# A change to a kernel

A Trainium2 kernel in raw Bass. Each change is traced through the code before it is run; then its result is given, and at the end why.

## The inputs

From the reference program:

~~~python
D_MODEL = 1024
BATCH = 1
SEQ = 1024
DEPTH = 2
POOL_WINDOWS = (2, 4, 8, 16)
N_POOL_GROUPS = 4
POOL_GROUP = D_MODEL // N_POOL_GROUPS
HEAD_DIM = 64
N_HEADS = D_MODEL // HEAD_DIM
N_KV_HEADS = 4
GROUP_SIZE = N_HEADS // N_KV_HEADS
N_BRANCH = 3
CMP_LEN = 32
CMP_STRIDE = 16
CMP_HIDDEN = 4 * HEAD_DIM
SLC_LEN = 64
N_SEL = 4
WINDOW = 256
Q_BLOCK = 128
FORCED_SCORE = 1.0e4
N_BUCKETS = 32
MAX_DISTANCE = 128
D_FF = (7 * D_MODEL) // 2
N_EXPERTS = 8
TOP_K = 2
EPS = 1e-6
NEG = -1e30
TINY = 1e-30
kernel_name = "yoco_pool_nsa_moe_hybrid"
_drawn_inputs = setup_inputs
def setup_inputs(seed: int = 0) -> dict:
    key = jax.random.key(seed)
    ks = iter(jax.random.split(key, 32))
    f32 = jnp.float32
    def nrm(shape, fan_in):
        return jax.random.normal(next(ks), shape, f32) * (fan_in ** -0.5)
    def gain(shape):
        return 1.0 + 0.05 * jax.random.normal(next(ks), shape, f32)
    n_a = DEPTH // 2
    n_b = DEPTH - n_a
    n_dense = (DEPTH + 1) // 2
    n_moe = DEPTH // 2
    HD = N_HEADS * HEAD_DIM
    return {
        "x": jax.random.normal(next(ks), (BATCH, SEQ, D_MODEL), f32),
        "rel_bias": 0.5 * jax.random.normal(next(ks), (N_BUCKETS, N_HEADS), f32),
        "norm_mix": gain((DEPTH, D_MODEL)),
        "norm_ffn": gain((DEPTH, D_MODEL)),
        "pool_w": nrm((n_a, N_POOL_GROUPS, POOL_GROUP, POOL_GROUP), POOL_GROUP),
        "pool_scale": gain((n_a, D_MODEL)),
        "norm_kv": gain((D_MODEL,)),
        "w_kv": nrm((D_MODEL, 2 * N_BRANCH * N_KV_HEADS * HEAD_DIM), D_MODEL),
        "g_k": gain((N_BRANCH, HEAD_DIM)),
        "cmp_pos": 0.1 * jax.random.normal(next(ks), (2, CMP_LEN, HEAD_DIM), f32),
        "cmp_w1": nrm((2, CMP_LEN * HEAD_DIM, CMP_HIDDEN), CMP_LEN * HEAD_DIM),
        "cmp_w2": nrm((2, CMP_HIDDEN, HEAD_DIM), CMP_HIDDEN),
        "w_qg": nrm((n_b, D_MODEL, HD + N_BRANCH * N_HEADS), D_MODEL),
        "g_q": gain((n_b, HEAD_DIM)),
        "w_o": nrm((n_b, HD, D_MODEL), HD),
        "ffn_wg": nrm((n_dense, D_MODEL, D_FF), D_MODEL),
        "ffn_wu": nrm((n_dense, D_MODEL, D_FF), D_MODEL),
        "ffn_wd": nrm((n_dense, D_FF, D_MODEL), D_FF),
        "router": nrm((n_moe, D_MODEL, N_EXPERTS), D_MODEL),
        "moe_wg": nrm((n_moe, N_EXPERTS, D_MODEL, D_FF), D_MODEL),
        "moe_wu": nrm((n_moe, N_EXPERTS, D_MODEL, D_FF), D_MODEL),
        "moe_wd": nrm((n_moe, N_EXPERTS, D_FF, D_MODEL), D_FF),
    }
def setup_inputs(seed=0):
    import zlib
    import numpy as np
    out = dict(_drawn_inputs(seed))
    spreads = {}
    factors = {'norm_kv': 2.702, 'g_k': 4.384, 'g_q': 4.023}
    for name, (base, spread) in spreads.items():
        noise = np.random.default_rng([zlib.crc32(name.encode()), seed]).standard_normal(out[name].shape)
        drawn = base * np.exp(spread * noise) if base else spread * noise
        out[name] = __import__('jax').numpy.asarray(drawn.astype(out[name].dtype))
    for name, factor in factors.items():
        out[name] = (out[name] * factor).astype(out[name].dtype)
    return out
~~~

## The kernel

This version passes the check below. Parts that the changes do not touch are left out, as marked.

~~~python
import concourse.bass as bass
from concourse import mybir
from contextlib import ExitStack, contextmanager
F32, F32R, I32, U32 = mybir.dt.float32, mybir.dt.float32r, mybir.dt.int32, mybir.dt.uint32
ALU, ACT, AX = mybir.AluOpType, mybir.ActivationFunctionType, mybir.AxisListType
SEQ, TILES, EPS = 1024, 8, 1e-6
N_GRP, GRP = 4, 256
N_EXP = 8
N_HEADS, N_KV, DH = 16, 4, 64
N_BUCKETS = 32
NEG, LOWEST = -1e30, -3.0e38
NEAR, CB = 384, 120
# ... lines 13 to 30 left out
P = 128
# ... lines 32 to 43 left out
def swiglu_jobs(nc, name, wgu, wd, jobs, n_jobs, gather, put, stores, last_base, ident, widths, row_weights, double, s_doubled):
    CAP = -(-max(widths) // P)
    with ExitStack() as ctx:
        new_semaphore = ctx.enter_context(phase_semaphores(nc))
        def sb(n, shape, dt=F32):
            return ctx.enter_context(nc.sbuf_tensor(f"{name}_{n}", shape, dt))
        def sem(n):
            return new_semaphore(f"{name}_{n}")
# ... lines 52 to 63 left out
        hid = [sb(f"hid{s}", [P, CAP * P]) for s in range(2)]
# ... lines 65 to 75 left out
        s_silu, s_hid, s_hhi, s_hlo = sem("silu_done"), sem("hid_done"), sem("hid_hi_done"), sem("hid_lo_done")
# ... lines 77 to 81 left out
        s_tr, s_tr_hi, s_tr_lo = sem("tr_done"), sem("tr_hi_done"), sem("tr_lo_done")
# ... lines 83 to 154 left out
        def _(pool):
# ... lines 156 to 165 left out
            def store_job(j):
                pool.memset(yacc[:, :, :], 0.0).then_inc(s_zeroed, 1)
                pool.wait_ge(s_tr, j * KT + KT)
# ... lines 169 to 179 left out
        def _(act):
            def tr_hi(j1):
                for k in range(KT):
                    act.wait_ge(s_tr, j1 * KT + (k + 1))
                    act.copy(ht_hi[:, k, :], ps[k % 4][:, 0:CAP * P]).then_inc(s_tr_hi, 1)
            def split(j, n, s, r):
                act.wait_ge(s_gu_loaded[r], gu_load_count(j, n, r))
                act.wait_ge(s_gu, j * MT + n + 1)
                act.copy(gu_hi[s][:, :, :, :].rearrange("p a k c -> p (a k c)"), gu_raw[r][:, :]).then_inc(s_gu_hi, 1)
# ... lines 189 to 192 left out
            def one_job(j, W):
                def job(W):
                    def silu(N, s):
# ... lines 196 to 199 left out
                        act.wait_ge(s_hid, N + 1)
                        act.activation(act_gate[s][:, 0:W], gate_ps[s][:, 0:W], ACT.Silu).then_inc(s_silu, 1)
                    def hidhi(N, Q, s, b):
                        act.wait_ge(s_yready, Q * 24 + 24)
                        if W == P:
                            act.wait_ge(s_hid_tr, N + 1)
                            act.copy(hid_hi[b][:, s, 0:W], up_ps[s][:, 0:W]).then_inc(s_hhi, 1)
                        else:
                            act.wait_ge(s_hid, N + 3)
                            act.copy(hid_hi[b][:, s, 0:W], hid[s][:, 0:W]).then_inc(s_hhi, 1)
                    def wdhi(q, b):
# ... lines 211 to 213 left out
                        act.copy(wd_hi[b][:, :, :], wd_raw[b][:, :, :]).then_inc(s_wd_hi, 1)
                    def post_and_split(m, q, s, b, r, first=False):
                        silu(j * MT + m, s)
                        if W == P and not first:
                            turned(m - 1, q if s else q - 1, 1 - s, b if s else 1 - b)
# ... lines 219 to 221 left out
                    def turned(m, q, s, b):
# ... lines 223 to 237 left out
                    if W == P:
                        turned(MT - 1, NG - 1, 1, 1)
# ... lines 240 to 243 left out
        def _(dve):
            dve.sem_inc(s_hid, 2)
# ... lines 246 to 249 left out
            def tr_lo(j1):
                for k in range(KT):
                    dve.wait_ge(s_tr_hi, j1 * KT + (k + 1))
                    dve.tensor_tensor(ht_lo[:, k, :], ps[k % 4][:, 0:CAP * P], ht_hi[:, k, :], ALU.subtract).then_inc(s_tr_lo, 1)
            def split(j, n, s, r):
                dve.wait_ge(s_gu_hi, j * MT + n + 1)
                dve.tensor_tensor(gu_lo[s][:, :, :, :].rearrange("p a k c -> p (a k c)"), gu_raw[r][:, :],
                                  gu_hi[s][:, :, :, :].rearrange("p a k c -> p (a k c)"), ALU.subtract).then_inc(s_gu_lo, 1)
# ... lines 258 to 261 left out
            def one_job(j, W):
                def job(W):
# ... lines 264 to 267 left out
                    def product(N, s):
                        dve.wait_ge(s_silu, N + 1)
                        dve.wait_ge(s_gu, N + 3)
                        dve.tensor_tensor(hid[s][:, 0:W], act_gate[s][:, 0:W],
                                          gate_ps[s][:, W:2 * W] if W == P else up_ps[s][:, 0:W], ALU.mult).then_inc(s_hid, 1)
                    def hidlo(N, s, b):
                        dve.wait_ge(s_hhi, N + 1)
                        if half_tile:
                            at = whole * P
                            dve.tensor_tensor(hid_lo[b][:, s, 0:at], hid[s][:, 0:at], hid_hi[b][:, s, 0:at], ALU.subtract)
                            dve.tensor_tensor(hid_hi[b][:, s, at + P // 2:W + P // 2], hid[s][:, at:W], hid_hi[b][:, s, at:W],
                                              ALU.subtract).then_inc(s_hlo, 1)
                            return
                        dve.tensor_tensor(hid_lo[b][:, s, 0:W], up_ps[s][:, 0:W] if W == P else hid[s][:, 0:W],
                                          hid_hi[b][:, s, 0:W], ALU.subtract).then_inc(s_hlo, 1)
                    def wdlo(q, b):
                        dve.wait_ge(s_wd_hi, j * NG + q + 1)
                        dve.tensor_tensor(wd_lo[b][:, :, :], wd_raw[b][:, :, :], wd_hi[b][:, :, :], ALU.subtract).then_inc(s_wd_lo, 1)
# ... lines 286 to 343 left out
        def _(pe):
            pe.sem_inc(s_gu, 2)
            pe.sem_inc(s_yready, 48)
            def transpose_rows(j1):
                pe.wait_ge(s_rows, j1 * 16 * CAP + 16 * CAP)
                for k in range(KT):
# ... lines 350 to 353 left out
                    last.then_inc(s_tr, 1)
            transpose_rows(0)
            def one_job(j, W):
                def job(W):
# ... lines 358 to 361 left out
                    def gate_up(n, s):
                        N = j * MT + n
                        pe.wait_ge(s_hid, N + 1)
# ... lines 365 to 387 left out
                    def turn_hidden(n, s):
                        N = j * MT + n
                        pe.wait_ge(s_hid, N + 3)
                        pe.wait_ge(s_hlo, N + 1)
                        pe.transpose(up_ps[s][:, 0:P], hid[s][:, 0:P], ident).then_inc(s_hid_tr, 1)
# ... lines 393 to 442 left out
                    pe.wait_ge(s_hid, j * MT + MT + 2)
# ... lines 444 to 452 left out
        self.eng, self.sem, self.base, self.n = eng, sem, base, 0
    def step(self, instruction):
        self.n += 1
        instruction.then_inc(self.sem, 1)
        self.eng.wait_ge(self.sem, self.base + self.n)
# ... lines 458 to 472 left out
def pool_mixer(nc, x, gain_mix, gain_ffn, pool_scale, pool_w, bands, x_mid, h_rows, h_parts, identity, ident,
               k_gains, k_gain_dram, rel_bias, onehot, vec_dram, ffn_wgu, gu_raw, s_gu_loaded):
    NB1, NK = N_BUCKETS + 1, (2 * N_KV + 1) * DH
    with ExitStack() as ctx:
        new_semaphore = ctx.enter_context(phase_semaphores(nc))
        def sb(n, shape, dt=F32):
            return ctx.enter_context(nc.sbuf_tensor(f"pool_{n}", shape, dt))
        def sem(n):
            return new_semaphore(f"pool_{n}")
# ... lines 482 to 556 left out
        def _(act):
# ... lines 558 to 571 left out
            for i in range(TILES):
# ... lines 573 to 575 left out
                act.copy(diff[i % 2][:, :, :], d_ps[i % 2][:, :, :]).then_inc(s_diff, 1)
# ... lines 577 to 580 left out
            for n, (a, b) in enumerate(spans):
# ... lines 582 to 584 left out
                act.copy(vec[:, a:b], vec_ps[n][0:N_HEADS, 0:b - a]).then_inc(s_vec_made, 1)
        @block.vector
        def _(dve):
# ... lines 588 to 599 left out
            def row_parts(i):
# ... lines 601 to 604 left out
                dve.tensor_tensor(t1, late_first, first, ALU.subtract).then_inc(s_parts, 1)
                dve.tensor_tensor(t3, late_second, late_first, ALU.subtract).then_inc(s_parts, 1)
                dve.wait_ge(s_parts, 4 * i + 1)
                dve.tensor_tensor(t2, late_second, t1, ALU.subtract).then_inc(s_parts, 1)
                dve.wait_ge(s_parts, 4 * i + 3)
                dve.tensor_tensor(t4, second, t2, ALU.subtract).then_inc(s_parts, 1)
# ... lines 611 to 668 left out
def dense_ffn(nc, h_rows, h_parts, gu_raw, s_gu_loaded, wgu, wd, hid_parts, wd_parts, x_mid, x1, ident, next_loads, last_loads, x_parts, row_sums, row_scales,
# ... lines 670 to 678 left out
    with ExitStack() as ctx:
        new_semaphore = ctx.enter_context(phase_semaphores(nc))
        def sb(stack, n, shape, dt=F32):
            return stack.enter_context(nc.sbuf_tensor(f"ffn_{n}", shape, dt))
        def sem(n):
            return new_semaphore(f"ffn_{n}")
# ... lines 685 to 704 left out
        hid = quarter[0].rearrange("p a (h n) -> p a h n", n=W)
# ... lines 706 to 713 left out
        s_turned, s_h_hi, s_h_lo = (sem(n) for n in ("turned", "h_hi_done", "h_lo_done"))
# ... lines 715 to 749 left out
        def _(sp):
# ... lines 751 to 764 left out
            def store_hidden(q):
                sp.wait_ge(s_hid_1, 2 * q + 2)
                sp.wait_ge(s_hid_2, 2 * q + 2)
                sp.dma_start(hid_rows[q // 2, q % 2][:, 0, :], hid[:, 0, 0, :]).then_inc(s_hid_out[q % 2], 16)
                sp.dma_start(hid_rows[q // 2, q % 2][:, 1:3, :], hid[:, 1, :, :]).then_inc(s_hid_out[q % 2], 16)
# ... lines 770 to 847 left out
        def _(act):
            def rows_hi(kind):
                for u, p, i in units()[4 * kind:4 * kind + 4]:
                    act.wait_ge(s_turned, u + 1)
                    act.copy(h_hi[p][:, :, i * P:(i + 1) * P], turn_bank(u)).then_inc(s_h_hi, 1)
            def weights_hi(n, p):
# ... lines 854 to 859 left out
                act.copy(w_hi[p][:, :, :].rearrange("p k n -> p (k n)"), weights(n, p)).then_inc(s_whi[p], 1)
            def take_p1(j):
# ... lines 862 to 864 left out
                act.copy(up_1[:, :], banks(j)[1][:, :]).then_inc(s_r1, 1)
# ... lines 866 to 873 left out
            def chunk_hi(x):
# ... lines 875 to 884 left out
                act.copy(a_hi[z][:, :, :], a_raw[r][:, :, :]).then_inc(s_hi, 1)
                act.copy(b_hi[z][:, :, :], b_raw[r][:, :, :]).then_inc(s_hi, 1)
# ... lines 887 to 921 left out
        def _(dve):
            def rows_lo(kind):
                for u, p, i in units()[4 * kind:4 * kind + 4]:
                    dve.wait_ge(s_h_hi, u + 1)
                    part = (slice(None), slice(None), slice(i * P, (i + 1) * P))
                    dve.tensor_tensor(h_lo[p][part], turn_bank(u), h_hi[p][part], ALU.subtract).then_inc(s_h_lo, 1)
            def last_row_parts(which):
                first, second, late_first, late_second = (h_rows[:, t, at:at + W] for t in (3, 7) for at in (0, W))
                t1, t2, t3, t4 = (h_parts[p][:, 3, :] for p in (5, 6, 7, 4))
                for p in which:
# ... lines 932 to 934 left out
                    dve.tensor_tensor(to, of, less, ALU.subtract).then_inc(s_last_part[p], 1)
            def weights_lo(n, p):
                dve.wait_ge(s_whi[p], n + 1)
                dve.tensor_tensor(w_lo[p][:, :, :].rearrange("p k n -> p (k n)"), weights(n, p),
                                  w_hi[p][:, :, :].rearrange("p k n -> p (k n)"), ALU.subtract).then_inc(s_wlo[p], 1)
            def sums(n, which):
                a11, a12, a21, a22 = (gu_raw[n % 2][:, at * W:(at + 1) * W] for at in range(4))
                if 1 in which:
# ... lines 943 to 945 left out
                    dve.tensor_tensor(w_sum[6][:, :], w_sum[5][:, :], a11, ALU.subtract).then_inc(s_sum, 1)
                if 3 in which:
                    dve.tensor_tensor(w_sum[7][:, :], a11, a21, ALU.subtract).then_inc(s_sum, 1)
                    dve.wait_ge(s_sum, 4 * n + 2)
                    dve.tensor_tensor(w_sum[3][:, :], a12, w_sum[6][:, :], ALU.subtract).then_inc(s_sum, 1)
# ... lines 951 to 969 left out
            def first_hidden(j):
# ... lines 971 to 975 left out
                dve.tensor_tensor(hid[:, j % 2, 0, :], act_1[:, :], up_1[:, :], ALU.mult).then_inc(s_hid_1, 1)
            def last_hidden(j):
                dve.wait_ge(s_act_2, j + 1)
                dve.wait_ge(s_up_2, j + 1)
                dve.tensor_tensor(hid[:, j % 2, 1, :], gate_2[:, :], up_2[:, :], ALU.mult).then_inc(s_hid_2, 1)
            def down_sum(q, n):
# ... lines 982 to 989 left out
                dve.tensor_tensor(to, of, less, ALU.subtract).then_inc(s_wd_sum, 1)
            def hidden_sum(q, n):
# ... lines 992 to 997 left out
                a11, a21, a12, a22 = (hid[:, a, h, :] for a in range(2) for h in range(2))
                s1, s2, s3, s4 = (hid_sum[:, t, :] for t in range(4))
                to, a, b = ((s1, a21, a22), (s2, s1, a11), (s3, a11, a21), (s4, a12, s2))[n]
                dve.tensor_tensor(to, a, b, ALU.add if n == 0 else ALU.subtract).then_inc(s_hid_sum, 1)
# ... lines 1002 to 1006 left out
            def chunk_lo(x):
                z, r = x % 3, x % 4
                dve.wait_ge(s_hi, 2 * x + 1)
                dve.tensor_tensor(a_lo[z][:, :, :], a_raw[r][:, :, :], a_hi[z][:, :, :], ALU.subtract)
                dve.wait_ge(s_hi, 2 * x + 2)
                dve.tensor_tensor(b_lo[z][:, :, :], b_raw[r][:, :, :], b_hi[z][:, :, :], ALU.subtract).then_inc(s_lo, 1)
# ... lines 1013 to 1171 left out
def project_heads(nc, h_rows, xt_lo, w_kvq, w_gate, k_gain, ident, qkv, kt_dram, qt_dram, gates, raw, w_lo1,
# ... lines 1173 to 1177 left out
    with ExitStack() as ctx:
        new_semaphore = ctx.enter_context(phase_semaphores(nc))
        def sb(n, shape, dt=F32):
            return ctx.enter_context(nc.sbuf_tensor(f"kvq_{n}", shape, dt))
        def sem(n):
            return new_semaphore(f"kvq_{n}")
# ... lines 1184 to 1197 left out
        hs = [sb(f"hs{s}", [P, 8]) for s in range(2)]
        minus_half = sb("minus_half", [P, 8])
        acc = [ctx.enter_context(nc.psum_tensor(f"kvq_acc{b}", [P, C], F32)) for b in range(4)]
        t_ps = [ctx.enter_context(nc.psum_tensor(f"kvq_t{s}", [P, KT, P], F32)) for s in range(2)]
        s_kg, s_gate_w, s_half, s_seen, s_side = (sem(n) for n in ("kg", "gate_w", "half", "seen", "side"))
        s_sq, s_rs, s_h, s_t, s_hi, s_lo = (sem(n) for n in ("sq", "rs", "h", "t", "hi", "lo"))
# ... lines 1204 to 1269 left out
        def _(pool):
# ... lines 1271 to 1283 left out
            def head_scale(n):
# ... lines 1285 to 1287 left out
                row_rstd(pool, Chain(pool, s_pool, TILES // 2 + m), hs[m % 2][:, 0:k], hs[m % 2][:, 0:k], DH,
# ... lines 1289 to 1300 left out
        def _(act):
# ... lines 1302 to 1319 left out
            def transposed_x(i):
                act.wait_ge(s_t, i + 1)
                act.copy(xt_hi[:, i, :].rearrange("p (k n) -> p k n", n=P), t_ps[i % 2][:, :, :]).then_inc(s_hi, 1)
# ... lines 1323 to 1329 left out
            def head_hi(n):
# ... lines 1331 to 1336 left out
                if n < 3 * TILES:
                    act.copy(k_view(m % 2)[:, :, 0, :].bitcast(F32R), nrm_heads(m % 2, heads))
                    act.copy(k_view(m % 2)[:, :, 1, :].bitcast(F32R), nrm_heads(m % 2, heads)).then_inc(s_hhi, 1)
                else:
                    act.copy(q_view(m % 2)[:, :, 0, :].bitcast(F32R), nrm_heads(m % 2, heads)).then_inc(s_hhi, 1)
            def transposed_heads(n):
# ... lines 1343 to 1346 left out
                act.copy(tout[m % 2][:, :], t_ps[m % 2][:, :, :].rearrange("p k t -> p (k t)")).then_inc(s_tout_made, 1)
# ... lines 1348 to 1375 left out
            for half in range(2):
                act.wait_ge(s_gate_tr, half + 1)
                act.copy(gates[:, 4 * half:4 * half + 4, :], acc[2 + half][:, :].rearrange("p (i n) -> p i n", n=P)[:, :, 0:NG3]
# ... lines 1379 to 1381 left out
        def _(dve):
            def normed_x(i):
# ... lines 1384 to 1386 left out
                dve.tensor_scalar(bt[i % 2].rearrange("p (h n) -> p h n", h=2), x1_rows[:, :, i, :], rs[:, i:i + 1], None, ALU.mult).then_inc(s_h, 1)
            def low_x(i):
# ... lines 1389 to 1391 left out
                dve.tensor_tensor(xt_lo[:, :, i, :], t_ps[i % 2][:, :, :].rearrange("p (h k) n -> p h (k n)", h=2),
                                  xt_hi[:, i, :].rearrange("p (h n) -> p h n", h=2), ALU.subtract).then_inc(s_lo, 1)
            def weight_lo(c, k):
                dve.wait_ge(s_whi, c * KT + k + 1)
                dve.scalar_tensor_tensor(out=w_lo[c % 2][:, k, :], in0=raw_part(c, k), scalar=gains[:, c, k:k + 1],
                                         in1=w_hi[c % 2][:, k, :], op0=ALU.mult, op1=ALU.subtract).then_inc(s_wlo, 1)
            def gate_weight_lo(k):
                dve.wait_ge(s_gate_hi, k + 1)
                dve.scalar_tensor_tensor(out=gate_lo[:, k, :], in0=gate_w[:, k, :], scalar=gains[:, NC, k:k + 1],
                                         in1=gate_hi[:, k, :], op0=ALU.mult, op1=ALU.subtract).then_inc(s_gate_lo, 1)
# ... lines 1402 to 1412 left out
            def scale_heads(n):
# ... lines 1414 to 1416 left out
                last = dve.tensor_tensor(nrm_heads(s, heads), acc[n % 4][:, 0:heads * DH].rearrange("p (h d) -> p h d", d=DH),
                                         hs[s][:, 0:heads].rearrange("p (h a) -> p h a", a=1).to_broadcast([P, heads, DH]), ALU.mult)
# ... lines 1419 to 1425 left out
            def sum_heads(n):
                m, heads = n - TILES, head_count(n)
                dve.wait_ge(s_hsq, m + 1)
                dve.tensor_reduce(hs[m % 2][:, 0:heads], nrm_heads(m % 2, heads),
                                  AX.X, ALU.add).then_inc(s_hsum, 1)
            def head_lo(n):
# ... lines 1432 to 1434 left out
                if n < 3 * TILES:
                    dve.tensor_tensor(k_view(s)[:, :, 2, :].bitcast(F32R), nrm_heads(s, heads), k_view(s)[:, :, 0, :], ALU.subtract)
                    dve.tensor_tensor(k_view(s)[:, :, 3, :].bitcast(F32R), nrm_heads(s, heads), k_view(s)[:, :, 0, :],
                                      ALU.subtract).then_inc(s_hlo, 1)
                else:
                    dve.tensor_tensor(q_view(s)[:, :, 1, :].bitcast(F32R), nrm_heads(s, heads), q_view(s)[:, :, 0, :],
                                      ALU.subtract).then_inc(s_hlo, 1)
# ... lines 1442 to 1482 left out
        def _(pe):
            def transpose_x(i):
                if i >= 2:
                    pe.wait_ge(s_h, i - 1)
# ... lines 1487 to 1550 left out
def compress_keys(nc, zrow, first_w1, pos, w1, w2, kc_gain, ident, kct, vc, gates, load_q):
    NBL = 64
    with ExitStack() as ctx:
        new_semaphore = ctx.enter_context(phase_semaphores(nc))
        def sb(n, shape, dt=F32):
            return ctx.enter_context(nc.sbuf_tensor(f"cmp_{n}", shape, dt))
        def sem(n):
            return new_semaphore(f"cmp_{n}")
        MP = SEQ // 2
        zt = [sb(f"zt{s}", [P, N_KV, MP + 8]) for s in range(2)]
        posT = sb("posT", [P, 2, 16])
        w1_one = sb("w1s1", [P, 16, 2 * P])
        w1s = [[first_w1[l // 8][:, l % 8, :] for l in range(16)], [w1_one[:, l, :] for l in range(16)]]
        w2s = sb("w2s", [P, 2, 2, DH])
        blk = [sb(f"blk{s}", [P, N_KV, NBL]) for s in range(2)]
        hidT = [sb(f"hidT{s}", [P, 2, N_KV, NBL]) for s in range(2)]
        kc = sb("kc", [NBL, N_KV, DH])
        sq = sb("sq", [NBL, N_KV, DH])
        ss = sb("ss", [NBL, N_KV])
        minus_half = sb("minus_half", [NBL, N_KV])
        kg = sb("kg", [NBL, DH])
        kst = sb("kst", [NBL, N_KV, 2, DH])
        t_ps = [ctx.enter_context(nc.psum_tensor(f"cmp_t{s}", [P, MP], F32)) for s in range(4)]
# ... lines 1574 to 1580 stand in the diff
        s_gate_exp, s_gate_sum, s_gates, s_vc = (sem(n) for n in ("gate_exp", "gate_sum", "gates", "vc"))
        hidden = [h_ps, [t_ps[2 + n][:, 0:N_KV * NBL].rearrange("p (g b) -> p g b", g=N_KV) for n in range(2)]]
        turned = [t_ps[g // 2][:, (g % 2) * NBL:(g % 2 + 1) * NBL] for g in range(N_KV)]
        K_OUT, K_NORM, K_TURN = 1, 4, 12
        block = ctx.enter_context(nc.Block())
        @block.sync
        def _(sp):
            sp.dma_start(posT[:, :, :], pos).then_inc(s_const, 16)
            for z in range(2):
                sp.dma_start(w2s[:, z, :, :], w2[z].rearrange("(k p) n -> p k n", p=P)).then_inc(s_const, 16)
            sp.dma_start(kg[:, :], kc_gain.to_broadcast([NBL, DH])).then_inc(s_const, 16)
            for z in range(2):
                sp.wait_ge(s_tr, (z + 1) * N_KV)
                load_q(sp, z)
        @block.gpsimd
        def _(pool):
            for z in range(2):
                pool.memset(zt[z][:, :, MP:MP + 8], 0.0).then_inc(s_zero, 1)
            pool.memset(minus_half[:, :], -0.5).then_inc(s_half, 1)
            pool.wait_ge(s_half, 1)
            pool.wait_ge(s_ss, 1)
            row_rstd(pool, Chain(pool, s_pool, 0), ss[:, :], ss[:, :], DH, minus_half[:, :]).then_inc(s_rs, 1)
        @block.scalar
        def _(act):
            act.dma_start(w1_one[:, :, :], w1[1].rearrange("(l p) n -> p l n", p=P)).then_inc(s_w1, 16)
            for z in range(2):
                for g in range(N_KV):
                    act.wait_ge(s_tr, z * N_KV + g + 1)
                    act.copy(zt[z][:, g, 0:MP], t_ps[g][:, :]).then_inc(s_zt, 1)
            act.activation(gates[:, :, :], gates[:, :, :], ACT.Exp, scale=-1.0).then_inc(s_gate_exp, 1)
            def hidden_act(z):
                for n in range(2):
                    act.wait_ge(s_h, z * 2 + n + 1)
                    act.activation(hidT[z][:, n, :, :], hidden[z][n][:, :, :], ACT.Silu).then_inc(s_hid, 1)
            hidden_act(0)
            act.wait_ge(s_norm, 1)
            for a in range(2):
# ... lines 1618 to 1627 stand in the diff
            def key_norm(step):
                if step == 0:
                    dve.wait_ge(s_o, 1)
                    chain.step(dve.tensor_copy(kc[:, :, :], o_ps[0][:, :, :]))
                elif step == 1:
                    chain.step(dve.tensor_tensor(sq[:, :, :], kc[:, :, :], kc[:, :, :], ALU.mult))
                elif step == 2:
                    dve.tensor_reduce(ss[:, :], sq[:, :, :], AX.X, ALU.add).then_inc(s_ss, 1)
                elif step == 5:
                    dve.wait_ge(s_rs, 1)
                    chain.step(dve.tensor_tensor(kc[:, :, :], kc[:, :, :],
                                                 ss[:, :].rearrange("p (h a) -> p h a", a=1).to_broadcast([NBL, N_KV, DH]), ALU.mult))
                elif step == 6:
                    dve.tensor_tensor(kc[:, :, :], kc[:, :, :],
                                      kg[:, :].rearrange("p (a d) -> p a d", a=1).to_broadcast([NBL, N_KV, DH]), ALU.mult).then_inc(s_norm, 1)
            def gate_part(step):
                if step == 0:
                    dve.wait_ge(s_gate_exp, 1)
                    dve.tensor_scalar(gates[:, :, :], gates[:, :, :], 1.0, None, ALU.add).then_inc(s_gate_sum, 1)
                elif 1 <= step <= TILES:
                    dve.wait_ge(s_gate_sum, 1)
                    dve.reciprocal(gates[:, step - 1, :], gates[:, step - 1, :]).then_inc(s_gates, 1)
            dve.wait_ge(s_const, 16 * 4)
            dve.wait_ge(s_zero, 2)
            for z in range(2):
                dve.wait_ge(s_zt, (z + 1) * N_KV)
                for l in range(16):
                    n = z * 16 + l
                    if n >= 2:
                        dve.wait_ge(s_h_step, n - 1)
                    dve.tensor_scalar(blk[l % 2][:, :, :], zt[z][:, :, l:l + 8 * (NBL - 1) + 1:8], posT[:, z, l:l + 1], None,
                                      ALU.add).then_inc(s_blk, 1)
                    if z == 0:
# ... lines 1661 to 1666 stand in the diff
            dve.wait_ge(s_vc, 1)
        @block.tensor
        def _(pe):
            for z in range(2):
                for g in range(N_KV):
                    if z == 1:
                        pe.wait_ge(s_zt, g + 1)
                    for m in range(MP // P):
                        last = pe.transpose(t_ps[g][:, m * P:(m + 1) * P], zrow[z][:, m, g, :, :].rearrange("p l d -> p (l d)"), ident)
                    last.then_inc(s_tr, 1)
            def outputs(z):
                pe.wait_ge(s_hid, z * 2 + 2)
                for g in range(N_KV):
                    for n in range(2):
                        last = pe.matmul(o_ps[z][:, g, :], hidT[z][:, n, g, :], w2s[:, z, n, :], start=(n == 0), stop=(n == 1))
                last.then_inc(s_o, 1)
            def turn_keys():
                pe.wait_ge(s_st, 2)
                for g in range(N_KV):
                    last = pe.transpose(turned[g], kst[:, g, :, :].rearrange("p a d -> p (a d)"), ident[0:NBL, 0:NBL])
                last.then_inc(s_ktr, 1)
            for z in range(2):
                for l in range(16):
                    pe.wait_ge(s_blk, z * 16 + l + 1)
                    if z == 1 and l == 0:
                        pe.wait_ge(s_w1, 16)
                    for n in range(2):
                        last = pe.matmul(hidden[z][n][:, :, :], w1s[z][l][:, n * P:(n + 1) * P], blk[l % 2][:, :, :],
                                         start=(l == 0), stop=(l == 15))
                        if l == 15:
                            last.then_inc(s_h, 1)
                    if l < 15:
                        last.then_inc(s_h_step, 1)
                    elif z == 0:
                        pe.wait_ge(s_h, 2)
# ... lines 1702 to 1707 left out
def bias_tables(eng, part, parts, bias_vec, win, win_mask, cmpb, done):
    first, last = (P * min(n, parts - 4) // (parts - 4) for n in (part, part + 1))
# ... lines 1710 to 1717 left out
    eng.dma_start(cmpb[16 * part:16 * part + 16, :, :], phases[:, :, 7 - part:7 - part + CB]).then_inc(done, 16)
    return last - first + 1
def attend(nc, qkv, kt_dram, qt, load_q, s_q, ot, s_ot_out, kt, kct, vc, gates, win, cmpb, sel_const, row_valid, ident, ot_dram, first_sum, shared,
           p_slc, first_out_weights):
    with ExitStack() as ctx:
        new_semaphore = ctx.enter_context(phase_semaphores(nc))
        def sb(n, shape, dt=F32):
            return ctx.enter_context(nc.sbuf_tensor(f"att_{n}", shape, dt))
        def sem(n):
            return new_semaphore(f"att_{n}")
        R = N_HEADS // N_KV
        NBL, NSB = 64, 16
        vs, vw = first_sum[:, :].rearrange("p (i n) -> p i n", i=TILES), sb("vw", [P, TILES, N_KV * DH])
        p_win = [sb(f"p_win{s}", [P, R, 3 * P]) for s in range(2)]
        p_cmp0, shares = (shared[:, n * D:(n + 1) * D].rearrange("p (h c) -> p h c", c=NBL) for n in range(2))
        p_cmp = [p_cmp0, sb("p_cmp1", [P, N_HEADS, NBL])[:, :, :]]
# ... lines 1734 to 1738 left out
        group_p = sb("group_p", [P, N_KV, NBL])
# ... lines 1740 to 1743 left out
        s_ps = [ctx.enter_context(nc.psum_tensor(f"att_s{s}", [P, SEQ], F32)) for s in range(2)]
        t_ps = [ctx.enter_context(nc.psum_tensor(f"att_t{s}", [P, R, P], F32)) for s in range(2)]
# ... lines 1746 to 1748 left out
        s_scores, s_sread, s_exp, s_scale, s_even_scaled, s_odd_scaled, s_win_scaled = (
# ... lines 1750 to 1752 left out
        s_tr, s_pt, s_pv, s_oevac = (sem(n) for n in ("tr", "pt", "pv", "oevac"))
        s_chain = sem("chain")
# ... lines 1755 to 1781 left out
        def _(sp):
# ... lines 1783 to 1791 left out
            for u in range(4 * TILES):
# ... lines 1793 to 1801 left out
                if u == 4 * (TILES - 1):
                    sp.wait_ge(s_tr, first_pt[u])
# ... lines 1804 to 1806 left out
        def _(pool):
            def scale_cmp(i):
                pool.wait_ge(s_cscale, i + 1)
                pool.tensor_tensor(p_cmp[i % 2][:, :, :], p_cmp[i % 2][:, :, :],
                                   c_scale[i % 2][:, :].rearrange("p (h a) -> p h a", a=1).to_broadcast([P, N_HEADS, NBL]),
                                   ALU.mult).then_inc(s_cscaled, 1)
            def near_bias(u, r):
# ... lines 1814 to 1816 left out
                if n >= 2:
                    v, q = divmod(n - 2, R)
                    pool.wait_ge(s_sread, unit_step(v + 8, 2 * q) + 1)
# ... lines 1820 to 1847 left out
        def _(act):
            def copy_pt(m):
                act.wait_ge(s_tr, m + 1)
                if m >= 4:
                    act.wait_ge(s_pv, m - 3)
                rows = NBL if m in first_pt else P
                act.copy(pt[m % 4][0:rows, :, :], t_ps[m % 2][0:rows, :, :]).then_inc(s_pt, 1)
# ... lines 1855 to 1859 left out
            def copy_out(u):
# ... lines 1861 to 1863 left out
                act.copy(ot[u % 2][:, :, :], o_ps[u % 2][:, 0:2 * P].rearrange("p (a q) -> p a q", a=2)).then_inc(s_oevac, 1)
# ... lines 1865 to 1869 left out
            def exp_cmp(i):
                act.wait_ge(s_cready, i + 1)
                act.activation(p_cmp[i % 2][:, :, :], p_cmp[i % 2][:, :, :], ACT.Exp, scale=-1.0).then_inc(s_cexp, 1)
            for i in range(TILES):
                for g in range(N_KV):
                    u = 4 * i + g
                    for b in range(8):
# ... lines 1877 to 1881 left out
                        act.wait_ge(s_sread, unit_step(u, b) + 1)
# ... lines 1883 to 1898 left out
        def _(dve):
            chain = Chain(dve, s_chain, 0)
            def bc(ap, n):
                return ap.rearrange("p (h a) -> p h a", a=1).to_broadcast([P, ap.shape[1], n])
            def scale_of(k):
                u, b = divmod(k, 8)
                i, g = divmod(u, 4)
                dve.wait_ge(s_exp, k + 2)
                if k >= 8:
                    dve.wait_ge(s_odd_scaled if b // 2 % 2 else s_even_scaled, (k - 8) // 4 + 1)
                at, c = (4 * g + b // 2) * 3 + 1, slice(k % 8, k % 8 + 2)
                chain.step(dve.reciprocal(sums[:, c], sums[:, c]))
                dve.tensor_tensor(scale[:, c], gates[:, i, at:at + 2], sums[:, c], ALU.mult).then_inc(s_scale, 1)
            def scale_win(k):
                u, b = divmod(k, 8)
                p = p_win[u % 2][:, b // 2, max(0, 2 - u // 4) * P:3 * P]
                dve.wait_ge(s_scale, k // 2 + 1)
                dve.tensor_scalar(p, p, scale[:, k % 8:k % 8 + 1], None, ALU.mult).then_inc(s_win_scaled, 1)
            def cmp_bias(i, g):
                n = cmp_step(i, g)
                dve.wait_ge(s_scores, n + 1)
# ... lines 1920 to 1927 stand in the diff
            def cmp_less(i):
                pc = p_cmp[i % 2]
                dve.tensor_tensor(pc[:, :, :], pc[:, :, :], bc(c_min[:, :], NBL), ALU.subtract).then_inc(s_cready, 1)
            def cmp_sum(i):
                pc = p_cmp[i % 2]
                dve.wait_ge(s_cexp, i + 1)
                chain.step(dve.tensor_reduce(c_rs[:, :], pc[:, :, :], AX.X, ALU.add))
                chain.step(dve.reciprocal(c_rs[:, :], c_rs[:, :]))
                if i == 0:
                    dve.wait_ge(s_const, 32)
                    chain.step(dve.tensor_scalar(c_rs[:, :], c_rs[:, :], valid[:, 0:1], None, ALU.mult))
            def cmp_scale(i):
                pc = p_cmp[i % 2]
                if i >= 2:
                    chain.step(dve.tensor_tensor(shares[:, :, :], pc[:, :, :], bc(c_rs[:, :], NBL), ALU.mult))
                    dve.wait_ge(s_cscaled, i - 1)
                dve.tensor_tensor(c_scale[i % 2][:, :], c_rs[:, :],
                                  gates[:, i, :].rearrange("p (h b) -> p h b", b=3)[:, :, 0], ALU.mult).then_inc(s_cscale, 1)
# ... lines 1946 to 1960 left out
            def select_blocks(i):
# ... lines 1962 to 1965 left out
                dve.tensor_scalar(sel[i % 2][:, :, :], pick[:, :, :], 1.0, NEG, ALU.subtract, ALU.mult).then_inc(s_sel, 1)
                dve.wait_ge(s_sel, i - 1)
            def add_bias(u, b):
# ... lines 1969 to 1971 left out
                ps = s_ps[n % 2]
                dve.wait_ge(s_scores, n + 1)
                if u >= 2 and b == 0:
                    dve.wait_ge(s_tr, first_pt[u - 1])
# ... lines 1976 to 1978 left out
                if b % 2 or i < 2:
# ... lines 1980 to 1985 left out
                    dve.tensor_tensor_reduce(out, win[:, h, 3 * P - keys:3 * P], ps[:, 0:keys], 1.0, -LOWEST,
                                             ALU.add, ALU.min, neg_max[:, c:c + 1]).then_inc(s_sread, 1)
                else:
# ... lines 1989 to 1995 left out
                    dve.tensor_tensor_reduce(out[:, far:far + 2 * P], near[m % 2][:, :], ps[:, far:far + 2 * P], 1.0,
                                             far_min[:, c:c + 1], ALU.add, ALU.min, neg_max[:, c:c + 1]).then_inc(s_sread, 1)
# ... lines 1998 to 2023 left out
                            elif at == SHARE_AT:
                                cmp_scale(i + 1)
                            elif i + 1 >= 2 and at == GROUP_AT:
                                group_shares(i + 1)
                            elif i + 1 >= 2 and at == BLOCK_AT:
                                block_scores(i + 1)
                            elif i + 1 >= 2 and at == TOP_AT:
                                best_block(i + 1)
                            elif i + 1 >= 2 and at == PICK_AT:
                                select_blocks(i + 1)
            scale_of(8 * 4 * TILES - 2)
            scale_win(8 * 4 * TILES - 1)
        @block.tensor
        def _(pe):
            def free_scores(n):
                if n >= 2:
                    pe.wait_ge(s_sread, n - 1)
            def cmp_scores(i, g):
# ... lines 2042 to 2048 stand in the diff
                i, g = divmod(u, 4)
                n = unit_step(u, b)
                free_scores(n)
                if g == 0 and b == 0:
                    pe.wait_ge(s_kt[i % 2], 16 * (i // 2 + 1))
                q = qt[i % 2][:, 4 * g + b // 2, :]
                t0 = max(0, i - 2) * P if b % 2 else 0
                for c0 in range(t0, (i + 1) * P, 512):
                    c1 = min(c0 + 512, (i + 1) * P)
                    for hl in range(2):
                        last = pe.matmul(s_ps[n % 2][:, c0 - t0:c1 - t0], q, kt[:, 4 * (b % 2) + g, hl, c0:c1],
                                         start=(hl == 0), stop=(hl == 1))
                last.then_inc(s_scores, 1)
            def of(m):
                u = max(x for x in range(4 * TILES) if first_pt[x] <= m)
                return u, key_tiles(u)[m - first_pt[u]]
            def transpose_p(m):
                u, (branch, col, t) = of(m)
# ... lines 2067 to 2076 left out
                for r in range(R):
                    if branch == "cmp":
                        last = pe.transpose(t_ps[m % 2][0:NBL, r, :], p_cmp[i % 2][:, 4 * g + r, :], ident)
# ... lines 2080 to 2082 left out
                last.then_inc(s_tr, 1)
            def values(m):
# ... lines 2085 to 2092 left out
                rows = NBL if branch == "cmp" else P
# ... lines 2094 to 2123 left out
def project_out(nc, ot_rows, w_o, x1, gain, router_gain, router, ident, x2_rows, h_rows, consts, before, token_ids, jobs, slot_ids, slot_to,
# ... lines 2125 to 2128 left out
    with ExitStack() as ctx:
        new_semaphore = ctx.enter_context(phase_semaphores(nc))
        def sb(n, shape, dt=F32):
            return ctx.enter_context(nc.sbuf_tensor(f"out_{n}", shape, dt))
        def sem(n):
            return new_semaphore(f"out_{n}")
# ... lines 2135 to 2150 left out
        chosen, both, ahead = sb("chosen", [P, TILES, 2, N_EXP]), sb("both", [P, TILES, N_EXP], F32R), sb("ahead", [P, TILES + 1, N_EXP], F32R)
# ... lines 2152 to 2163 left out
        t_ps = ctx.enter_context(nc.psum_tensor("out_t", [P, KT, P], F32))
# ... lines 2165 to 2170 left out
        s_whi, s_wlo, s_othi, s_otlo, s_mm, s_x2, s_sq, s_rs, s_h, s_t, s_xT, s_l = (
# ... lines 2172 to 2182 left out
        def _(sp):
# ... lines 2184 to 2210 left out
            for i in range(TILES):
# ... lines 2212 to 2216 left out
                sp.wait_ge(s_h, i + 1)
# ... lines 2218 to 2253 left out
        def _(act):
            def weights_hi(n):
                c, half = divmod(n, 2)
                act.wait_ge(s_w[n], 16)
                act.copy(w_hi[:, c, half * HK:(half + 1) * HK, :], w_raw[n][:, :, :]).then_inc(s_whi, 1)
            def rows_hi(i):
# ... lines 2260 to 2262 left out
                act.copy(ot_hi[i % 2][:, :, :], ot[i % 2][:, :, :]).then_inc(s_othi, 1)
            def turned(i):
                for half in range(2):
# ... lines 2266 to 2269 left out
                    act.copy(xT[i % 2][:, ks, :], t_ps[:, ks, :]).then_inc(s_xT, 1)
# ... lines 2271 to 2279 left out
            for i in range(TILES):
                if i:
                    turned(i - 1)
# ... lines 2283 to 2290 left out
            turned(TILES - 1)
            take_ratio(TILES - 1)
        @block.vector
        def _(dve):
            chain = Chain(dve, s_chain, 0)
            def weights_lo(n):
# ... lines 2297 to 2299 left out
                dve.tensor_tensor(w_lo[part], w_raw[n][:, :, :], w_hi[part], ALU.subtract).then_inc(s_wlo, 1)
            def rows_lo(i):
                dve.wait_ge(s_othi, i + 1)
                dve.tensor_tensor(ot_lo[i % 2][:, :, :], ot[i % 2][:, :, :], ot_hi[i % 2][:, :, :], ALU.subtract).then_inc(s_otlo, 1)
# ... lines 2304 to 2320 left out
            def choose(i):
# ... lines 2322 to 2336 left out
                dve.tensor_tensor(apart[:, i:i + 1], top[:, 1, i:i + 1], top[:, 0, i:i + 1], ALU.subtract).then_inc(s_apart, 1)
                dve.wait_ge(s_ahead, i + 1)
            def place_rows(i):
# ... lines 2340 to 2353 left out
                dve.tensor_tensor(gate_lo[:, i, :], weights[:, i, :], gate_hi[:, i, :].bitcast(F32), ALU.subtract).then_inc(s_slot, 1)
            def normed(i):
# ... lines 2356 to 2358 left out
                dve.scalar_tensor_tensor(out=ht[i % 2][:, :], in0=x2[i % 3][:, :], scalar=rs[:, i:i + 1], in1=g[:, :],
                                         op0=ALU.mult, op1=ALU.mult).then_inc(s_h, 1)
# ... lines 2361 to 2390 left out
            do(left[:, :, :], last(total_ps, LONGEST), const("skip").rearrange("p (e c) -> p e c", c=LONGEST), ALU.subtract)
            do(above[:, :, :], mid(flat, NW), const("limit").rearrange("p (n e) -> p n e", e=E3), ALU.is_gt)
            reduce(level[:, :], above[:, :, :].rearrange("p n e -> p e n"))
            chain.step(dve.scalar_tensor_tensor(out=key[:, :], in0=level[:, :], scalar=float(E3), in1=const("index"),
                                                op0=ALU.mult, op1=ALU.subtract))
            do(square[:, :, :], mid(key[:, :], E3), last(key[:, :], E3), ALU.is_gt)
            reduce(order[:, :], square[:, :, :])
            do(height[:, :], level[:, :], above[:, JOB_WIDTHS.index(384), :], ALU.subtract)
# ... lines 2399 to 2415 left out
            do(ends[:, NW:2 * NW - 1], ends[:, 0:NW - 1], ends[:, 1:NW], ALU.subtract)
# ... lines 2417 to 2426 left out
        def _(pe):
# ... lines 2428 to 2442 left out
            def turn(i, half):
# ... lines 2444 to 2446 left out
                for k in range(half * HK, (half + 1) * HK):
                    turned = pe.transpose(t_ps[:, k, :], x2[i % 3][:, k * P:(k + 1) * P], ident)
                turned.then_inc(s_t, 1)
# ... lines 2450 to 2497 left out
def trunk(nc, x, onehot, rel_bias, gain_mix0, gain_ffn0, gain_ffn1, pool_w, pool_scale, chunk_gains, w_kvq, w_gate, k_gains,
# ... lines 2499 to 2505 left out
    qt_dram = dram("qt", [SEQ, N_HEADS * P])
# ... lines 2507 to 2510 left out
    with ExitStack() as whole:
        def sb(stack, name, shape, dt=F32):
            return stack.enter_context(nc.sbuf_tensor(name, shape, dt))
# ... lines 2514 to 2529 left out
                   k_gains, k_gain_dram, rel_bias, onehot, bias_vec, ffn_wgu, gu_raw, s_gu_first)
        parts.close()
        normed = [first_sum[:, at:at + D].rearrange("p (h n) -> p h n", h=2) for at in (D, 0)]
        def projection_inputs(sp):
            sp.dma_start(gains[:, :, :], chunk_gains).then_inc(s_gain, 16)
            sp.dma_start(shared[:, :], w_kvq[0:P, 0:2 * D]).then_inc(s_raw_first, 16)
        def first_out_weights(sp):
            sp.dma_start(shared[:, :], w_o[0:P, 0:2 * D]).then_inc(s_wo_first, 16)
        def projection_halves(sp, places):
            for n, place in enumerate(places):
                sp.dma_start(place, w_kvq[0:P, (2 + n) * D:(3 + n) * D].rearrange("p (k n) -> p k n", k=2)).then_inc(s_raw_last, 16)
        raw_last = dense_ffn(nc, h_rows, h_parts, gu_raw, s_gu_first, ffn_wgu, ffn_wd, hid_parts, wd_parts, x_mid, x1, ident,
                  projection_inputs, projection_halves, gu_raw, row_sums, row_scales, normed, s_x1_out)
        fore.close()
        with ExitStack() as turned:
            xt_lo = sb(turned, "kvq_xt_lo", [P, 2, TILES, D // 2], F32R)
        with ExitStack() as att:
            p_slc = [sb(att, f"att_p_slc{s}", [P, N_HEADS // N_KV, SEQ]) for s in range(2)]
# ... lines 2548 to 2554 stand in the diff
            s_q = [nc.alloc_semaphore(f"queries{s}") for s in range(2)]
            def load_q(sp, i):
                sp.dma_start(qt[i % 2].bitcast(F32), qt_dram[i * P:(i + 1) * P, :].rearrange("p (h t) -> p h t", t=P)
                             ).then_inc(s_q[i % 2], 16)
            with ExitStack() as early:
                raw = [shared[:, :].rearrange("p (k n) -> p k n", k=KT // 2), sb(early, "kvq_raw", [P, KT // 2, 512])[:, :, :]]
                zrow = [w_lo1[:, 4 * z:4 * z + 4, :].bitcast(F32).rearrange("p m (g l d) -> p m g l d", g=N_KV, l=2) for z in range(2)]
                first_w1 = [half.rearrange("p k n -> p (k n)").rearrange("p (l n) -> p l n", n=2 * P) for half in raw]
                def compress_inputs(sp, done):
                    for z in range(2):
                        rows = qkv[:, z * 256:(z + 1) * 256].rearrange("(m p l) (g d) -> p m g l d", p=P, l=2, d=DH)
                        for m in range(SEQ // 2 // P):
                            for l in range(2):
                                sp.dma_start(zrow[z][:, m, :, l, :], rows[:, m, :, l, :]).then_inc(done, 16)
                    for half in range(2):
                        sp.dma_start(first_w1[half], cmp_w1[0].rearrange("(l p) n -> p l n", p=P)[:, 8 * half:8 * half + 8, :]
                                     ).then_inc(done, 16)
                    return 18
                project_heads(nc, h_rows[:, :, :], xt_lo, w_kvq, w_gate, k_gain_dram[:, 0:2 * N_KV * DH], ident, qkv, kt_dram, qt_dram, gates, raw, w_lo1,
                              lambda sp, m, parts, done: bias_tables(sp, m, parts, bias_vec, win, win_mask, cmpb, done),
                              compress_inputs, first_sum, gains, row_sums, row_scales, normed, raw_last, s_raw_first, s_raw_last, s_gain, s_x1_out)
                compress_keys(nc, zrow, first_w1, cmp_pos, cmp_w1, cmp_w2, k_gain_dram[:, 2 * N_KV * DH:(2 * N_KV + 1) * DH],
                              ident, kct, vc, gates, load_q)
            kt = sb(att, "kt", [P, 2 * N_KV, 2, SEQ], F32R)
            attend(nc, qkv, kt_dram, qt, load_q, s_q, ot, s_ot_out, kt, kct, vc, gates, win, cmpb, sel_const, row_valid, ident, ot_dram, first_sum, shared,
# ... lines 2580 to 2640 left out
def shape_constants():
# ... lines 2642 to 2645 left out
        last = N_BUCKETS - 1
# ... lines 2647 to 2663 left out
    blk = np.arange(nsb)[None, :]
    for i in range(TILES):
        own = 2 * i + np.arange(P)[:, None] // 64
        sel[:, i] = np.where((blk >= 1) & (blk <= own - 2), 0, -8)
        sel[:, TILES + i] = (blk == 0) | (blk == own) | (blk == own - 1)
# ... lines 2669 to 2725 left out
~~~

## The check

Each version is built for the chip and then run in the instruction-level simulator with its race detector on. The run must end, and the outputs must be finite and agree with the reference within bounds. A version can fail by a data race, a semaphore race, a deadlock, NaN or inf, wrong values, a read of memory that it has not written, or a refusal by the build. The simulator fills memory that was never written with NaN and refuses most reads of bytes that still belong to an earlier tile.

## Change 1, to the kernel above

~~~diff
--- before.py
+++ after.py
@@ -1574,7 +1574,7 @@
         h_ps = [ctx.enter_context(nc.psum_tensor(f"cmp_h{s}", [P, N_KV, NBL], F32)) for s in range(2)]
         o_ps = [ctx.enter_context(nc.psum_tensor(f"cmp_o{s}", [NBL, N_KV, DH], F32)) for s in range(2)]
         s_const, s_half, s_zero = sem("const"), sem("half"), sem("zero")
-        s_tr, s_zt, s_blk, s_h, s_hid, s_o, s_fin = (sem(n) for n in ("tr", "zt", "blk", "h", "hid", "o", "fin"))
+        s_tr, s_zt, s_blk, s_h, s_hid, s_o, s_fin, s_key_lo = (sem(n) for n in ("tr", "zt", "blk", "h", "hid", "o", "fin", "key_lo"))
         s_chain, s_pool, s_ss, s_rs, s_norm, s_st, s_ktr = (
             sem(n) for n in ("chain", "pool", "ss", "rs", "norm", "st", "ktr"))
         s_h_step, s_w1 = sem("h_step"), sem("w1")
@@ -1618,10 +1618,9 @@
                 act.copy(kst[:, :, a, :], kc[:, :, :]).then_inc(s_st, 1)
             act.wait_ge(s_ktr, 1)
             for g in range(N_KV):
-                for copy in range(2):
-                    act.copy(kct[:, g, copy * NBL:(copy + 1) * NBL], turned[g][0:P, :]).then_inc(s_fin, 1)
+                act.copy(kct[:, g, 0:NBL], turned[g][0:P, :]).then_inc(s_fin, 1)
             hidden_act(1)
-            act.wait_ge(s_fin, 2 * N_KV)
+            act.wait_ge(s_fin, N_KV)
         @block.vector
         def _(dve):
             chain = Chain(dve, s_chain, 0)
@@ -1661,6 +1660,10 @@
                         gate_part(l - 5)
                     else:
                         key_norm(l - K_NORM)
+            for g in range(N_KV):
+                dve.wait_ge(s_fin, g + 1)
+                dve.tensor_tensor(kct[:, g, NBL:2 * NBL], turned[g][0:P, :], kct[:, g, 0:NBL], ALU.subtract).then_inc(s_key_lo, 1)
+            dve.wait_ge(s_key_lo, N_KV)
             dve.wait_ge(s_gates, TILES)
             dve.wait_ge(s_o, 2)
             dve.tensor_copy(vc[:, :, :], o_ps[1][:, :, :]).then_inc(s_vc, 1)
@@ -1920,8 +1923,9 @@
                 if i >= 2 and g == 0:
                     dve.wait_ge(s_tr, first_pt[4 * (i - 1) - 1] + 1)
                 hs = slice(4 * g, 4 * g + 4)
-                dve.tensor_tensor(p_cmp[i % 2][:, hs, :], s_ps[n % 2][:, 0:4 * P].rearrange("p (r c) -> p r c", c=P)[:, :, 0:NBL],
-                                  cmpb[:, hs, 56 - 8 * i:56 - 8 * i + NBL], ALU.add).then_inc(s_sread, 1)
+                by_keys = s_ps[n % 2][:, 0:4 * P].rearrange("p (r c) -> p r c", c=P)
+                chain.step(dve.tensor_tensor(p_cmp[i % 2][:, hs, :], by_keys[:, :, 0:NBL], cmpb[:, hs, 56 - 8 * i:56 - 8 * i + NBL], ALU.add))
+                dve.tensor_tensor(p_cmp[i % 2][:, hs, :], by_keys[:, :, NBL:2 * NBL], p_cmp[i % 2][:, hs, :], ALU.add).then_inc(s_sread, 1)
             def cmp_min(i):
                 dve.wait_ge(s_sread, cmp_step(i, 3) + 1)
                 chain.step(dve.tensor_reduce(c_min[:, :], p_cmp[i % 2][:, :, :], AX.X, ALU.min))
@@ -2042,7 +2046,7 @@
                 n = cmp_step(i, g)
                 free_scores(n)
                 for r in range(R):
-                    last = pe.matmul(s_ps[n % 2][:, r * P:(r + 1) * P], qt[i % 2][:, 4 * g + r, :].bitcast(F32), kct[:, g, :],
+                    last = pe.matmul(s_ps[n % 2][:, r * P:(r + 1) * P], qt[i % 2][:, 4 * g + r, :], kct[:, g, :],
                                      start=True, stop=True)
                 last.then_inc(s_scores, 1)
             def scores(u, b):
@@ -2548,7 +2552,7 @@
             win = sb(att, "win", [P, N_HEADS, 3 * P])
             cmpb = sb(att, "cmpb", [P, N_HEADS, CB])
             gates = sb(att, "gates", [P, TILES, 3 * N_HEADS])
-            kct = sb(att, "kct", [P, N_KV, P])
+            kct = sb(att, "kct", [P, N_KV, P], F32R)
             vc = sb(att, "vc", [P // 2, N_KV, DH])
             w_lo1 = sb(att, "kvq_lo1", [P, KT, 512], F32R)
             qt = [w_lo1[:, 4 * s:4 * s + 4, :].rearrange("p a (b t) -> p (a b) t", t=P) for s in range(2)]
~~~

### Trace

1. Hunks in order.
- compress_keys gets a semaphore `s_key_lo`.
- Scalar: `kct[:, g, 0:NBL]` is written once per g, the second copy goes, and the closing wait becomes `N_KV`.
- Vector: after the z loop, four subtracts write `kct[:, g, 64:128]` from `turned[g]` (PSUM `t_ps[0]`, `t_ps[1]`), followed by a wait on `s_key_lo` for 4.
- attend `cmp_bias`: one add becomes two, the first through `chain.step`, reading columns 0:64 and 64:128 of each 128-column group of `s_ps[n % 2]`.
- attend `cmp_scores`: `qt` is used without `.bitcast(F32)`.
- trunk: `kct` becomes F32R with the same shape and bytes.

2. What do the columns of `kct` mean now? `kst[:, :, a, :]` is `kc` for a = 0 and 1, so `turned[g]` is [128, 64] with the key on partitions 0:64 and again on 64:128. The scalar copy into F32R gives the rounded part, and the subtract gives the remainder. `q_view` slots 0 and 1 hold the rounded q and its remainder, which supply the 128 contraction rows. A matmul over `kct[:, g, :]` therefore gives q·k_hi in columns 0:64 and q·k_lo in 64:128. Their sum is q·k, and the second add forms exactly that. Before the change both halves were equal and only 0:NBL was read.

3. Is the precision enough for block selection? `scores` already uses the same split, `q` against `kt` at hl = 0 and 1, all F32R. The remainder carries the bits lost by the first rounding, so the error should be near fp32 rounding. The mask values in `cmpb` dominate whichever part is added first.

4. Scalar counts. `s_fin` now reaches 1, 2, 3, 4 for g = 0..3, and `act.wait_ge(s_fin, N_KV)` asks for 4. The vector waits for g + 1 = 1..4. One engine increments, so each value identifies one copy. The printed lines show no other wait on `s_fin`; lines 1702 to 1707 are left out.

5. Can the new vector waits close a cycle? They stand after the whole z loop. `s_fin` needs `s_ktr`, which needs `s_st` 2, which needs `s_norm`. `s_norm` comes from `key_norm` step 6, issued inside the z = 1 iterations at l = 10, earlier on the same queue. `turn_keys` waits only for `s_st`; its call site is not printed, but the scalar queue already needs `s_ktr` before `hidden_act(1)`. The tensor engine needs `s_blk` up to 32, all issued before the new loop. Then `outputs(1)` needs `s_hid` 4, which follows the scalar copies and does not depend on the vector subtracts. `dve.wait_ge(s_o, 2)` is met after that. No cycle appears.

6. Does anything overwrite `turned[g]` before the vector reads it? The banks are `t_ps[0]` for g = 0, 1 and `t_ps[1]` for g = 2, 3. `hidden[1]` is `t_ps[2]` and `t_ps[3]`, and `outputs(1)` writes `o_ps[1]`. The transposes are all finished, because `last.then_inc(s_ktr, 1)` is on the last one and matmuls complete in order. The subtracts are covered by `dve.wait_ge(s_key_lo, N_KV)` before the block ends, so the next phase finds them complete.

7. Do the scalar and vector engines read one bank together? After `s_fin` 1 the vector may read `turned[0]` (bank `t_ps[0]`, columns 0:64) while the scalar engine copies `turned[1]` (the same bank, columns 64:128). The same holds for g = 2 and 3. If the z loop ends after all four copies, the overlap does not occur; if the keys turn late, it does. Only reads are involved, so no bytes can be raced. The Trainium skill's PSUM page says that on the chip even two reads of one bank and quadrant raise a collision. Whether the simulator counts read against read is not stated. This stays open as the main risk.

8. How likely is that overlap? `K_NORM = 4` puts `key_norm` step 6 at l = 10, and the name `K_TURN = 12` suggests a turn near l = 12 of z = 1, with its use unprinted. The vector leaves the loop near l = 15, gated by `s_h_step`. Four 64-column scalar copies may have ended by then. The overlap is possible but not certain.

9. Operand legality. The subtract has one PSUM input and one SBUF input, starts at partition 0 and writes F32R to SBUF; `head_lo` has F32R outputs, and `low_x` has the PSUM-minus-rounded form. Each `cmp_bias` add has one PSUM input. The matmul now has F32R on both sides, as `scores` has, and `kct` is produced entirely by F32R writes. The moving width is 128, which `scores` also uses at i = 0. Each r is a single matmul with `start=True`, so clearing the bank's bits loses no partial sum.

10. `cmp_bias` order. The first add writes `p_cmp[i % 2][:, hs, :]`, and `chain.step` increments `s_chain` and waits before the second add reads it. That is needed, since vector program order does not make a read-after-write safe. The second add is in place over an identical access pattern. `s_sread` is still incremented once per step, by the second add, so `free_scores` at n - 1 and `cmp_min` at `cmp_step(i, 3) + 1` keep their numbers. The first add's PSUM read is finished too, through the chain wait. `Chain` counts in Python, so the 32 extra steps shift later targets consistently.

11. Does the old `p_cmp` slot stay protected? `dve.wait_ge(s_tr, first_pt[4 * (i - 1) - 1] + 1)` precedes both adds. The other lines of attend touch `kct` only in the matmul.

12. Weighing. Values, counts, dtypes and ordering close. The riskiest new access is the vector read of `turned[g]` beside the scalar copy of the other half of its bank. Its data order is closed by `dve.wait_ge(s_fin, g + 1)`, leaving only a read-read bank overlap on some schedules. The forecast is a pass, with a bank conflict as the alternative.

Verdict before the run: it passes the check (chance of passing: 78 in 100).

### Result

The version failed with a data race.

~~~text
PsumBankConflict: PSUM bank conflict (core 0): DVE READ(cmp_t0) and the earlier Activation READ(cmp_t0) both use PSUM bank 0, partitions 0-31, and nothing orders them: the earlier instruction is Activation instruction #629 and engine DVE is only synchronized with Activation instructions through #628.
Prior Instruction I-11194 : ACT TensorCopy out=[dt.float32r@kct_set+128:[[512, 128], [1, 64]]] in=[dt.float32@cmp_t0_set+64:[[512, 128], [1, 64]]]  update:S[cmp_fin]++1
Current Instruction I-11299 : DVE TensorTensor wait:S[cmp_fin]>=1 out=[dt.float32r@kct_set+64:[[512, 128], [1, 64]]] in=[dt.float32@cmp_t0_set:[[512, 128], [1, 64]], dt.float32r@kct_set:[[512, 128], [1, 64]]] op=AluOpType.subtract  update:S[cmp_key_lo]++1
~~~

## Trying a fix

Step 7 found this: Activation #629, output `kct_set+128`, is the g = 1 copy reading `cmp_t0_set+64`; DVE's g = 0 subtract, synchronized through #628 by `s_fin` 1, reads bank 0 too. The repair tried here places each bank's subtracts after both its copies.

~~~diff
--- before.py
+++ after.py
@@ -1662,5 +1662,5 @@
                         key_norm(l - K_NORM)
             for g in range(N_KV):
-                dve.wait_ge(s_fin, g + 1)
+                dve.wait_ge(s_fin, N_KV)
                 dve.tensor_tensor(kct[:, g, NBL:2 * NBL], turned[g][0:P, :], kct[:, g, 0:NBL], ALU.subtract).then_inc(s_key_lo, 1)
             dve.wait_ge(s_key_lo, N_KV)
~~~

With `s_fin` at 4, all four scalar reads of `t_ps[0]` and `t_ps[1]` are complete before the first subtract, and the following `hidden_act(1)` reads only `t_ps[2]` and `t_ps[3]`. The copies depend on `s_ktr` and on nothing after the z loop, so no cycle appears, and the count of 4 is reached. The remaining risk is a fault that the first stop hid in `attend`, such as a rounding difference that changes a block selection. Chance of passing: 87 in 100.

The patched version passed the check.

The run confirms that waiting for `s_fin` 4 clears the conflict and that no further fault stops this check; nothing was run on a chip. The fault is cured with more order than needed: the subtracts for g = 0 and 1 now also wait for the copies of `turned[2]` and `turned[3]`, which lie in another bank, so that overlap is given up. The change itself stays whole, and no other printed place needs mending. The try's "no cycle appears" rests partly on left-out lines, since the call of `turn_keys` is not printed. The patch only moves to g = 0 a wait for 4 that the same loop already made at g = 3, and the run ended.

## Why change 1 failed

The deciding rule is in the Trainium skill's PSUM page: two different engines on one bank and quadrant at once collide, reads against reads and disjoint columns included. It reports wrong data for such reads on trn2, so a chip would be harmed whenever the two overlap in time. Before the change only the scalar engine read `turned[g]`, in its own queue order, so no second reader had to be ordered.

The trace in hindsight. Step 7 found the exact pair, the same bank and the rule, then left it open: "Whether the simulator counts read against read is not stated." The skill page cited in that step includes reads against reads, which was reason enough to order the two. The same step's "so no bytes can be raced" is false for the chip: that page reports that colliding readers mostly get wrong data.

Step 8 then asked the wrong question. It weighed whether "Four 64-column scalar copies may have ended by then", which is timing. The race detector asks for an ordering: a wait for `s_fin` 1 orders the vector behind one copy, whatever the distance in time. The printed `turned[g]` formula and the wait for g + 1 settle that before any run.

Step 12 turned this into a pass by speaking of a bank overlap "on some schedules" and treating data order as enough. Its "Values, counts, dtypes and ordering close" is false for the ordering, which this pair of reads leaves open. The semaphore counts in step 4 hold.

To carry over. When a change makes a second engine read or write PSUM that another engine also uses, map each slice to its bank and 32-partition quadrants. Require an order, in either direction, between any two accesses of different engines that share a bank and a quadrant, reads against reads included, not only between accesses to the same slice.
